# A change to a kernel

A Trainium2 kernel in Tile. Each change is traced through the code before it is run; then its result is given, and at the end why.

## The inputs

From the reference program:

~~~python
D_MODEL = 1024
BATCH = 1
SEQ = 256
DEPTH = 1
N_HEADS = 8
HEAD_DIM = D_MODEL // N_HEADS
ATTN_WIDTH = N_HEADS * HEAD_DIM
CONV_WIDTH = D_MODEL
CONV_KERNEL = 31
MOBA_BLOCK = 256
MOBA_TOPK = 3
Q_CHUNK = 64
D_FF = -(-8 * D_MODEL // (3 * 256)) * 256
EPS = 1e-6
IN_SPLITS = (CONV_WIDTH, CONV_WIDTH, ATTN_WIDTH, ATTN_WIDTH, ATTN_WIDTH, D_MODEL, D_MODEL)
IN_WIDTH = sum(IN_SPLITS)
kernel_name = 'hybrid_conformer_conv_moba_swiglu'
_first_inputs = setup_inputs
_narrow_inputs = setup_inputs
_drawn_inputs = setup_inputs
def setup_inputs(seed: int = 0) -> dict:
    key = jax.random.key(seed)
    ks = jax.random.split(key, 20)
    f32 = jnp.float32
    def nrm(k, shape, fan_in):
        return jax.random.normal(k, shape, f32) * (fan_in ** -0.5)
    def gain(k, shape):
        return 1.0 + 0.01 * jax.random.normal(k, shape, f32)
    def bias(k, shape):
        return 0.01 * jax.random.normal(k, shape, f32)
    return {
        'x': jax.random.normal(ks[0], (BATCH, SEQ, D_MODEL), f32),
        'norm1_g': gain(ks[1], (DEPTH, D_MODEL)),
        'w_in': nrm(ks[2], (DEPTH, D_MODEL, IN_WIDTH), D_MODEL),
        'dw_w': nrm(ks[3], (DEPTH, CONV_KERNEL, CONV_WIDTH), CONV_KERNEL),
        'dw_b': bias(ks[4], (DEPTH, CONV_WIDTH)),
        'conv_ln_g': gain(ks[5], (DEPTH, CONV_WIDTH)),
        'conv_ln_b': bias(ks[6], (DEPTH, CONV_WIDTH)),
        'w_conv_out': nrm(ks[7], (DEPTH, CONV_WIDTH, D_MODEL), CONV_WIDTH),
        'q_norm_g': gain(ks[8], (DEPTH, HEAD_DIM)),
        'k_norm_g': gain(ks[9], (DEPTH, HEAD_DIM)),
        'w_attn_out': nrm(ks[10], (DEPTH, ATTN_WIDTH, D_MODEL), ATTN_WIDTH),
        'w_out': nrm(ks[11], (DEPTH, D_MODEL, D_MODEL), D_MODEL),
        'norm2_g': gain(ks[12], (DEPTH, D_MODEL)),
        'w_ffn_gate': nrm(ks[13], (DEPTH, D_MODEL, D_FF), D_MODEL),
        'w_ffn_up': nrm(ks[14], (DEPTH, D_MODEL, D_FF), D_MODEL),
        'w_ffn_down': nrm(ks[15], (DEPTH, D_FF, D_MODEL), D_FF),
    }
def setup_inputs(seed=0):
    import zlib
    import numpy as np
    out = dict(_first_inputs(seed))
    spreads = {}
    factors = {'norm1_g': 8.0,
     'dw_b': 7.615,
     'conv_ln_g': 8.0,
     'conv_ln_b': 8.0,
     'q_norm_g': 8.0,
     'k_norm_g': 8.0,
     'norm2_g': 8.0}
    for name, (base, spread) in spreads.items():
        noise = np.random.default_rng([zlib.crc32(name.encode()), seed]).standard_normal(out[name].shape)
        drawn = base * np.exp(spread * noise) if base else spread * noise
        out[name] = __import__('jax').numpy.asarray(drawn.astype(out[name].dtype))
    for name, factor in factors.items():
        out[name] = (out[name] * factor).astype(out[name].dtype)
    return out
def setup_inputs(seed=0):
    out = dict(_narrow_inputs(seed))
    wider = {'dw_b': 4.81, 'conv_ln_g': 7.59, 'conv_ln_b': 7.52, 'norm2_g': 4.64}
    for name, times in wider.items():
        mean = out[name].mean()
        out[name] = (mean + times * (out[name] - mean)).astype(out[name].dtype)
    return out
def setup_inputs(seed=0):
    import zlib
    import numpy as np
    out = dict(_drawn_inputs(seed))
    spreads = {}
    factors = {}
    for name, (base, spread) in spreads.items():
        noise = np.random.default_rng([zlib.crc32(name.encode()), seed]).standard_normal(out[name].shape)
        drawn = base * np.exp(spread * noise) if base else spread * noise
        out[name] = __import__('jax').numpy.asarray(drawn.astype(out[name].dtype))
    for name, factor in factors.items():
        out[name] = (out[name] * factor).astype(out[name].dtype)
    return out
~~~

## The kernel

This version passes the check below. Lines that stand in the diff are not repeated here, as marked.

~~~python
from collections import defaultdict
from contextlib import ExitStack
import concourse.bass as bass
import concourse.tile as tile
from concourse import mybir
from concourse.masks import make_identity
from concourse._compat import with_exitstack
F32 = mybir.dt.float32
F32R = mybir.dt.float32r
BF16 = mybir.dt.bfloat16
AF = mybir.ActivationFunctionType
ALU = mybir.AluOpType
PSUM = bass.MemoryType.PSUM
P = 128
D = 1024
S = 256
T = S // P
H = 8
KC = 31
FF = 2816
KD = D // P
# ... lines 22 to 27 stand in the diff
C_DB, C_LG, C_LB, C_G2 = (KD * i for i in range(4))
# ... lines 29 to 85 stand in the diff
            at["dma"] += 1
    def on_pool(i):
        return POOL_FROM <= i < POOL_TO and i % POOL_EVERY == POOL_EVERY - 1
# ... lines 89 to 96 stand in the diff
                if i == 0:
                    split_x(part.start)
                nc.scalar.copy(hi[i][:, part, :], r[:, part, :])
                eng.tensor_sub(lo[i][:, part, :], r[:, part, :], hi[i][:, part, :].bitcast(F32))
            at["split"] += 1
    def pair(name):
        return (
# ... lines 104 to 133 stand in the diff
    nc.gpsimd.memset(mone, -1.0)
    dist = cst.tile([P, 3, P], F32, name="dist")
    for b, base in ((0, 0), (1, -P), (2, 0)):
        nc.gpsimd.iota(dist[:, b, :], pattern=[[1, P]], base=base, channel_multiplier=-1,
                       allow_small_or_imprecise_dtypes=True)
    for b in (0, 2):
        nc.gpsimd.affine_select(out=dist[:, b, :], in_=dist[:, b, :], compare_op=ALU.is_ge, fill=-BIG,
                                base=0, pattern=[[-1, P]], channel_multiplier=1)
# ... lines 142 to 183 stand in the diff
            load["turn"] += 1
            ch = live[load["turn"] % len(live)]
            conv_tap(ch)
# ... lines 187 to 231 stand in the diff
        for t in range(T):
            for j in range(2):
                nc.tensor.transpose(tr[:, t, j * P : (j + 1) * P], cacc[2 * p + j][:, t * P : (t + 1) * P], ident)
# ... lines 235 to 241 stand in the diff
            nc.vector.bn_aggr(mv[:, t, :], bst[:, t])
        rsqrt_mean(lr, mv[:, :, 1], 1, T)
        for t in range(T):
            nc.vector.tensor_scalar(yt[0][:, t, :], yt[0][:, t, :], mv[:, t, 0:1], lr[:, t : t + 1],
                                    op0=ALU.subtract, op1=ALU.mult)
    def norm_back(k2):
        if not yT:
            yT[0] = pair("y")
        yh, yl = yT[0]
        tr = bank(f"yb{k2}", 2, S)
        sl = sm.tile([P, 2, S], F32, tag="u", name=f"sl{k2}")
        for j in range(2):
            for t in range(T):
                nc.tensor.transpose(tr[:, j, t * P : (t + 1) * P],
                                    yt[0][:, t, (k2 + j) * P : (k2 + j + 1) * P], ident)
        for j in range(2):
            k = k2 + j
            nc.scalar.activation(sl[:, j, :], tr[:, j, :], AF.Silu, bias=prm[:, C_LB + k : C_LB + k + 1],
                                 scale=prm[:, C_LG + k : C_LG + k + 1])
        nc.scalar.copy(yh[:, k2 : k2 + 2, :], sl)
        nc.vector.tensor_sub(yl[:, k2 : k2 + 2, :], sl, yh[:, k2 : k2 + 2, :].bitcast(F32))
    vs = {}
    qk = {}
    def normed(name, b):
        def done(slot, acc):
            st = {}
            def squares(t):
                if t == 0:
# ... lines 270 to 283 stand in the diff
                o = qk[name, b]
                for h in range(4):
                    nc.scalar.activation(o[:, t, h * P : (h + 1) * P], acc[t][:, h * P : (h + 1) * P], AF.Copy,
                                         scale=st["m"][:, t, h : h + 1])
            late[slot + 1].append(lambda: squares(0))
            late[slot + 2].append(lambda: squares(1))
            late[slot + 2].append(root)
            late[slot + 3].append(lambda: scale(0))
            pre[slot + 4].append(lambda: scale(1))
        return done
    def v_done(b):
        def done(slot, acc):
# ... lines 296 to 306 stand in the diff
        vh = slice(h * P, (h + 1) * P)
        halves = ((0, slice(0, 1)), (1, slice(1, 3)))
        s = {}
        def turn():
            tq = bank(f"tq{h}", 4, P)
# ... lines 312 to 323 stand in the diff
            nc.tensor.matmul(s["sc"][:, 1:3, :], s["q"][:, P:], s["k"], start=True, stop=True)
            most()
        def most():
            s["nmx"] = sm.tile([P, T], F32, tag="nmx", name=f"nmx{h}")
            for t, b in halves:
                nc.vector.tensor_tensor_reduce(s["bias"][:, b, :], s["sc"][:, b, :], s["bias"][:, b, :], scale=-1.0,
# ... lines 330 to 336 stand in the diff
                                     accum_out=den[:, t : t + 1])
            nc.gpsimd.tensor_tensor(den, den, mone, op=ALU.pow)
        def divide():
            for t, b in halves:
                nc.scalar.activation(s["p"][:, b, :], s["p"][:, b, :], AF.Copy, scale=s["den"][:, t : t + 1])
        def turn_p():
# ... lines 343 to 349 stand in the diff
                aoT[0] = pair("ao")
            pv = bank(f"pv{h}", S)
            nc.tensor.matmul(pv, vs[0][:, 0, vh], s["pT"][:, 0:2, :], start=True, stop=False)
            nc.tensor.matmul(pv[:, P:], vs[0][:, 1, vh], s["pT"][:, 2, :], start=False, stop=True)
            nc.scalar.copy(aoT[0][0][:, h, :], pv)
            nc.vector.tensor_sub(aoT[0][1][:, h, :], pv, aoT[0][0][:, h, :].bitcast(F32))
        for i in (first, slot, slot + 4, slot + 5):
            busy[i] += 1
        pe_side[first] += 0.45
        pe_side[slot] += 0.65
        pe_side[slot + 4] += 0.35
        pe_side[slot + 5] += 0.65
        dve_side[slot] += 0.7
        dve_side[slot + 5] += 0.35
        jobs[first].append(turn)
        jobs[slot].append(score)
        pre[slot + 2].append(expo)
# ... lines 367 to 505 stand in the diff
    def between(i, part):
        if i == 0:
            load_x(part.start, part.stop)
            if part.stop == G:
                load_x(2, 4)
# ... lines 511 to 619 stand in the diff
    feed, args = {}, []
    for name, a in arrays.items():
# ... lines 622 to 629 stand in the diff
~~~

## The check

Each version is built for the chip and then run in the instruction-level simulator with its race detector on. The run must end, and the outputs must be finite and agree with the reference within bounds. A version can fail by a data race, a semaphore race, a deadlock, NaN or inf, wrong values, a read of memory that it has not written, or a refusal by the build. The simulator fills memory that was never written with NaN and refuses most reads of bytes that still belong to an earlier tile. Tile gives a tile its slot at its first write; tiles of one tag take their slots in the order in which the code first writes them, while other ready work may be reordered; a deadlock over slots is found when the kernel is built.

## Change 1, to the kernel above

~~~diff
--- before.py
+++ after.py
@@ -22,6 +22,7 @@
 KF = FF // P
 CW = 512
 G = 2
+U = 8
 EPS = 1e-6
 BIG = 1e30
 N_DW = KD * KC
@@ -29,57 +30,62 @@
 C_QG = 4 * KD
 C_KG = C_QG + 1
 C_DW = C_KG + 1
-N_PAR = C_DW + N_DW
+N_PAR = 384
 RAW_BUFS = 5
-POOL_FROM, POOL_TO = 12, 60
+POOL_FROM, POOL_TO = 10, 58
 POOL_EVERY = 2
-SPL_BUFS = 8
-AHEAD = 6
+SPL_BUFS = 7
+AHEAD = 5
+RAW_CONV = 3
+RAW_FF = 3
+N_FROM = 6
 HEAD_STEP = ((0, 3, 6, 9), (0, 3, 5, 7))
-SLOT = 2.6
-LOW_PART = 1.14
-TAP = 0.4
-TAP_ALONE = 0.53
+SLOT = 2.75
+LOW_PART = 1.28
+TAP = 0.39
+TAP_ALONE = 0.45
 LAG = 1.0
-REFILL = 2
 WARM = 8
 TABLE_SLOT = 57
-class Chunk:
-    def __init__(self, name, w, lhs, nk, done):
-        self.name, self.w, self.lhs, self.nk, self.done = name, w, lhs, nk, done
+class Rows:
+    def __init__(self, name, w, act, nk, done):
+        self.name, self.w, self.act, self.nk, self.done = name, w, act, nk, done
+        self.acc = None
+class Cols:
+    def __init__(self, name, w, act, nk, done):
+        self.name, self.w, self.act, self.nk, self.done = name, w, act, nk, done
         self.acc = None
 @with_exitstack
-def hybrid_block(ctx: ExitStack, tc: tile.TileContext, x, xT, par, w_in, w_co, w_ao, w_o, w_gu, w_dn, out):
+def hybrid_block(ctx: ExitStack, tc: tile.TileContext, xT, par, w_cv, w_qkv, w_g, w_co, w_ao, w_o, w_gu, w_dn, out):
     nc = tc.nc
-    cst = ctx.enter_context(tc.tile_pool(name="cst", bufs=1))
     wp = ctx.enter_context(tc.tile_pool(name="wp", bufs=1))
     t8 = ctx.enter_context(tc.tile_pool(name="t8", bufs=2))
+    cst = ctx.enter_context(tc.tile_pool(name="cst", bufs=1))
     sm = ctx.enter_context(tc.tile_pool(name="sm", bufs=2))
     ps = ctx.enter_context(tc.tile_pool(name="ps", bufs=1, space=PSUM))
     early = ctx.enter_context(ExitStack())
     ea = early.enter_context(tc.tile_pool(name="ea", bufs=1))
     ctx.enter_context(tc.manual_schedule())
     def bank(name, *shape):
-        return ps.tile([P, *shape], F32, tag="tr", bufs=2, name=name)
+        return ps.tile([P, *shape], F32, tag="tr", bufs=4, name=name)
     slots = []
     pre, jobs, post, late = (defaultdict(list) for _ in range(4))
     busy = defaultdict(int)
     pe_side, dve_side = defaultdict(float), defaultdict(float)
-    def add(*chunks):
-        n = chunks[0].nk // G
-        parts = [range(n)] if len(chunks) == 1 else [range(n // 2), range(n // 2, n)]
-        for part in parts:
-            for c in chunks:
-                slots.extend((c, g) for g in part)
+    def add(c):
+        n = c.nk // G if isinstance(c, Rows) else c.w.shape[0]
+        slots.extend((c, g) for g in range(n))
     raw, hi, lo = {}, {}, {}
     at = {"dma": 0, "split": 0}
+    def shape_of(i):
+        return (G, CW) if isinstance(slots[i][0], Rows) else (U, P)
     def parts(i):
-        return [slice(j, j + 1) for j in range(G)] if i < 3 else [slice(0, G)]
+        return [slice(j, j + 1) for j in range(G)] if i < 3 else [slice(None)]
     def stream_dma(upto):
         while at["dma"] < min(upto, len(slots)):
             i = at["dma"]
             c, g = slots[i]
-            raw[i] = wp.tile([P, G, CW], F32, tag="raw", bufs=RAW_BUFS, name=f"raw{i}")
+            raw[i] = wp.tile([P, *shape_of(i)], F32, tag="raw", bufs=RAW_BUFS, name=f"raw{i}")
             for part in parts(i):
                 nc.sync.dma_start(raw[i][:, part, :], c.w[g][:, part, :])
                 between(i, part)
@@ -89,8 +95,8 @@
     def stream_split(upto):
         while at["split"] < min(upto, len(slots)):
             i = at["split"]
-            hi[i] = wp.tile([P, G, CW], F32R, tag="whi", bufs=SPL_BUFS, name=f"whi{i}")
-            lo[i] = wp.tile([P, G, CW], F32R, tag="wlo", bufs=SPL_BUFS, name=f"wlo{i}")
+            hi[i] = wp.tile([P, *shape_of(i)], F32R, tag="whi", bufs=SPL_BUFS, name=f"whi{i}")
+            lo[i] = wp.tile([P, *shape_of(i)], F32R, tag="wlo", bufs=SPL_BUFS, name=f"wlo{i}")
             r = raw.pop(i)
             eng = nc.gpsimd if on_pool(i) else nc.vector
             for part in parts(i):
@@ -104,30 +110,41 @@
             t8.tile([P, KD, S], F32R, tag="t8h", name=name + "h"),
             t8.tile([P, KD, S], F32R, tag="t8l", name=name + "l"),
         )
-    def mm3(c, i, g, t, acc=None, cols=slice(0, CW), first=0, last=None):
-        xh, xl = c.lhs()
-        acc = c.acc[t] if acc is None else acc
-        last = c.nk - 1 if last is None else last
+    def mm_rows(c, i, g, t):
+        xh, xl = c.act()
         tok = slice(t * P, (t + 1) * P)
         for j in range(G):
             k = g * G + j
-            nc.tensor.matmul(acc, xh[:, k, tok], hi[i][:, j, cols], start=(k == first), stop=False)
-            nc.tensor.matmul(acc, xl[:, k, tok], hi[i][:, j, cols], start=False, stop=False)
-            nc.tensor.matmul(acc, xh[:, k, tok], lo[i][:, j, cols], start=False, stop=(k == last))
+            nc.tensor.matmul(c.acc[t], xh[:, k, tok], hi[i][:, j, :], start=(k == 0), stop=False)
+            nc.tensor.matmul(c.acc[t], xl[:, k, tok], hi[i][:, j, :], start=False, stop=False)
+            nc.tensor.matmul(c.acc[t], xh[:, k, tok], lo[i][:, j, :], start=False, stop=(k == c.nk - 1))
+    def mm_cols(c, i, g, units, slot):
+        xh, xl = c.act()
+        for u in units:
+            n, k = divmod(g * U + u, c.nk)
+            if k == 0:
+                c.acc = ps.tile([P, S], F32, tag="mm", bufs=4, name=f"{c.name}{n}")
+            nc.tensor.matmul(c.acc, hi[i][:, u, :], xh[:, k, :], start=(k == 0), stop=False)
+            nc.tensor.matmul(c.acc, hi[i][:, u, :], xl[:, k, :], start=False, stop=False)
+            nc.tensor.matmul(c.acc, lo[i][:, u, :], xh[:, k, :], start=False, stop=(k == c.nk - 1))
+            if k == c.nk - 1:
+                c.done(slot, n, c.acc)
     prm = cst.tile([P, N_PAR], F32, name="prm")
-    xt = ea.tile([P, KD, S + 1], F32, tag="vs", name="xt")
-    xs = cst.tile([P, T, D], F32, name="xs")
+    xt = cst.tile([P, KD, S], F32, name="xt")
+    g1 = cst.tile([P, KD], F32, name="g1")
     warm = cst.tile([P, CW], BF16, name="warm")
     nc.vector.memset(warm, 0.0)
     tiny = cst.tile([P, 1], F32, name="tiny")
     def load_table(func):
         nc.scalar.activation(tiny, warm[:, :1], func)
-    load_table(AF.Sigmoid)
+    load_table(AF.Tanh)
     wps = bank("wps", CW)
     for _ in range(WARM):
         nc.tensor.matmul(wps, warm[:, :P], warm, start=True, stop=True)
     ident = cst.tile([P, P], F32, name="ident")
     make_identity(nc, ident)
+    allone = cst.tile([P, P], F32, name="allone")
+    nc.gpsimd.memset(allone, 1.0)
     mhalf = cst.tile([P, 8], F32, name="mhalf")
     nc.gpsimd.memset(mhalf, -0.5)
     mone = cst.tile([P, T], F32, name="mone")
@@ -142,42 +159,86 @@
     def rsqrt_mean(o, ss, n, width):
         nc.gpsimd.tensor_scalar(o, ss, 1.0 / n, EPS, op0=ALU.mult, op1=ALU.add)
         nc.gpsimd.tensor_tensor(o, o, mhalf[:, :width], op=ALU.pow)
-    xg, aoT, yT, mT, hT = {}, {}, {}, {}, {}
+    xg, xn, aoT, yT, mT, hT, hn = {}, {}, {}, {}, {}, {}, {}
     rstd = cst.tile([P, T], F32, name="rstd")
-    rhalf = cst.tile([P, T], F32, name="rhalf")
-    rstd2 = cst.tile([P, T], F32, name="rstd2")
     gqs = cst.tile([P, 1], F32, name="gqs")
+    row = {}
     def r1(t):
         return rstd[:, t : t + 1]
-    cacc, ca = {}, {}
+    def row_norm(which, sq):
+        def sums():
+            ss = bank(f"ss{which}", T)
+            for t in range(T):
+                nc.tensor.matmul(ss[:, t : t + 1], sq[:, t * P : (t + 1) * P], allone[:, :1], start=True, stop=True)
+            nc.vector.tensor_scalar(rstd, ss, 1.0 / D, EPS, op0=ALU.mult, op1=ALU.add)
+            nc.gpsimd.tensor_tensor(rstd, rstd, mhalf[:, :T], op=ALU.pow)
+            row["d"] = sm.tile([P, S], F32, tag="diag", bufs=1, name=f"diag{which}")
+            for t in range(T):
+                nc.gpsimd.tensor_scalar_mul(row["d"][:, t * P : (t + 1) * P], ident, r1(t))
+        def spread():
+            rb = bank(f"rb{which}", S)
+            for t in range(T):
+                nc.tensor.matmul(rb[:, t * P : (t + 1) * P], allone, row["d"][:, t * P : (t + 1) * P],
+                                 start=True, stop=True)
+            row[which] = cst.tile([P, S], F32, tag="row", bufs=1, name=f"row{which}")
+            nc.scalar.copy(row[which], rb)
+        return sums, spread
+    def normalize(src, g, to, k2, which):
+        n = sm.tile([P, 2, S], F32, tag="u", name=f"n{which}{k2}")
+        ks = slice(k2, k2 + 2)
+        for j in range(2):
+            nc.vector.scalar_tensor_tensor(n[:, j, :], src[:, k2 + j, :], g(k2 + j), row[which],
+                                           op0=ALU.mult, op1=ALU.mult)
+        nc.scalar.copy(to[0][:, ks, :], n)
+        nc.vector.tensor_sub(to[1][:, ks, :], n, to[0][:, ks, :].bitcast(F32))
+    def g1_of(k):
+        return g1[:, k : k + 1]
+    def g2_of(k):
+        return prm[:, C_G2 + k : C_G2 + k + 1]
+    cin, cacc, th = {}, {}, {}
     yt = {}
     bst = sm.tile([P, T, 4, 6], F32, bufs=1, name="bst")
     mv = sm.tile([P, T, 2], F32, bufs=1, name="mv")
     lr = sm.tile([P, T], F32, bufs=1, name="lr")
-    chains = [{"j": None, "k": 0, "next": b} for b in range(2)]
+    chains = [{"j": None, "k": 0} for _ in range(2)]
+    ready, ended = [], set()
     load = {"pe": 0.0, "dve": 0.0, "turn": 0}
-    def clear(ch):
-        j = ch["next"]
-        cv = ch["cv"] = ps.tile([P, KC - 1 + S], F32, tag=f"cv{j % 2}", bufs=1, name=f"cv{j}")
-        nc.vector.memset(cv[:, : KC - 1], 0.0)
-    def refill(ch):
-        j, cv = ch["next"], ch["cv"]
-        for t in range(T):
-            nc.tensor.transpose(cv[:, KC - 1 + t * P : KC - 1 + (t + 1) * P],
-                                ca[j // 2][:, t, (j % 2) * P : (j % 2 + 1) * P], ident)
-        cacc[j] = ea.tile([P, S], F32, tag="cacc", bufs=4, name=f"cacc{j}")
-        ch["j"], ch["k"], ch["next"] = j, 0, j + 2
+    def conv_done(slot, n, acc):
+        j, up = divmod(n, 2)
+        scaled = j < RAW_CONV
+        def gate():
+            th[j] = sm.tile([P, S], F32, tag="e0", bufs=3, name=f"th{j}")
+            src = acc
+            if scaled:
+                src = sm.tile([P, S], F32, tag="e2", name=f"cg{j}")
+                nc.vector.tensor_mul(src, acc, row["x"])
+            nc.scalar.activation(th[j], src, AF.Tanh, scale=0.5)
+        def value():
+            src = acc
+            if scaled:
+                src = sm.tile([P, S], F32, tag="e2", name=f"cu{j}")
+                nc.vector.tensor_mul(src, acc, row["x"])
+            cin[j] = ea.tile([P, KC - 1 + S], F32, tag="cin", bufs=8, name=f"cin{j}")
+            nc.gpsimd.memset(cin[j][:, : KC - 1], 0.0)
+            nc.vector.scalar_tensor_tensor(cin[j][:, KC - 1 :], th[j], 1.0, src, op0=ALU.add, op1=ALU.mult)
+            ready.append(j)
+        (pre if not scaled else late)[slot + 1].append(value if up else gate)
+        dve_side[slot + 1] += (0.48 if up else 0.0) + (0.48 if scaled else 0.0)
     def conv_tap(ch):
         j, k = ch["j"], ch["k"]
         w = prm[:, C_DW + j * KC + k : C_DW + j * KC + k + 1]
-        src = ch["cv"][:, k : k + S]
+        src = cin[j][:, k : k + S]
         if k == 0:
+            cacc[j] = ea.tile([P, S], F32, tag="cacc", bufs=4, name=f"cacc{j}")
             nc.vector.tensor_scalar(cacc[j], src, w, prm[:, C_DB + j : C_DB + j + 1], op0=ALU.mult, op1=ALU.add)
         else:
             nc.vector.scalar_tensor_tensor(cacc[j], src, w, cacc[j], op0=ALU.mult, op1=ALU.add)
         ch["k"] += 1
     def run_taps(slot, until):
         while load["dve"] + TAP <= until:
+            for ch in chains:
+                if ch["j"] is None and ready:
+                    ch["j"], ch["k"] = ready.pop(0), 0
             live = [ch for ch in chains if ch["j"] is not None]
             if not live:
                 return
@@ -187,45 +248,20 @@
             load["dve"] += TAP if len(live) > 1 else TAP_ALONE
             if ch["k"] == KC:
                 j, ch["j"] = ch["j"], None
-                want_refill(slot, ch)
-                if j % 2:
-                    last = j == KD - 1
-                    at_ = slot + 3
+                ended.add(j)
+                if j ^ 1 in ended:
+                    last = len(ended) == KD
+                    at_ = slot + 2
                     while not last and busy[at_] > 1:
                         at_ += 1
                     busy[at_] += 1
-                    jobs[at_].append(lambda p=j // 2: norm_stats(p))
+                    jobs[at_].append(lambda p=j // 2, last=last: norm_stats(p, last))
                     pe_side[at_] += 0.45
                     dve_side[at_] += 0.7
                     if last:
                         for i in range(4):
                             (post if i % 2 else jobs)[at_ + 2 + i // 2].append(lambda i=i: norm_back(2 * i))
-    def want_refill(slot, ch):
-        j = ch["next"]
-        if j < KD and j // 2 in ca:
-            clear(ch)
-            slot += REFILL
-            post[slot].append(lambda: refill(ch))
-            pe_side[slot] += 0.25
-            dve_side[slot] += 0.1
-    def conv_done(p):
-        def done(slot, acc):
-            first = slot + (2 if p == 0 else 1)
-            def gate():
-                a = ea.tile([P, T, 256], F32, tag="ca", bufs=4, name=f"ca{p}")
-                for t in range(T):
-                    sg = sm.tile([P, 256], F32, tag="e0", name=f"csg{p}{t}")
-                    nc.scalar.activation(sg, acc[t][:, :256], AF.Sigmoid, scale=r1(t))
-                    nc.vector.scalar_tensor_tensor(a[:, t, :], acc[t][:, 256:], r1(t), sg, op0=ALU.mult, op1=ALU.mult)
-                ca[p] = a
-                for ch in chains:
-                    if ch["j"] is None and ch["next"] // 2 == p:
-                        clear(ch)
-                        (jobs[first + 2] if p == 0 else post[first]).append(lambda ch=ch: refill(ch))
-            pre[first].append(gate)
-            dve_side[first] += 0.8
-        return done
-    def norm_stats(p):
+    def norm_stats(p, last):
         if not yt:
             yt[0] = ea.tile([P, T, D], F32, tag="yt", name="yt")
         tr = bank(f"ytr{p}", T, 256)
@@ -235,7 +271,7 @@
         nc.scalar.copy(yt[0][:, :, p * 256 : (p + 1) * 256], tr)
         for t in range(T):
             nc.vector.bn_stats(bst[:, t, p, :], tr[:, t, :])
-        if p == KD // 2 - 1:
+        if last:
             norm_scale()
     def norm_scale():
         for t in range(T):
@@ -270,14 +306,12 @@
                     st["sq"] = sm.tile([P, T, 4], F32, tag="sq", name="sq")
                 sq = st["sq"]
                 for h in range(4):
-                    junk = sm.tile([P, P], F32, tag="junk", name="junk")
-                    nc.scalar.activation(junk, acc[t][:, h * P : (h + 1) * P], AF.Square, scale=r1(t),
+                    junk = ea.tile([P, P], F32, tag="junk", bufs=2, name="junk")
+                    nc.scalar.activation(junk, acc[t][:, h * P : (h + 1) * P], AF.Square,
                                          accum_out=sq[:, t, h : h + 1])
             def root():
                 m = st["m"] = sm.tile([P, T, 4], F32, tag="m", name="m")
                 rsqrt_mean(m.rearrange("p t h -> p (t h)"), st["sq"].rearrange("p t h -> p (t h)"), P, 8)
-                for t in range(T):
-                    nc.gpsimd.tensor_scalar_mul(m[:, t, :], m[:, t, :], r1(t))
             def scale(t):
                 if t == 0:
                     qk[name, b] = ea.tile([P, T, CW], F32, tag=name, name=f"{name}{b}")
@@ -296,11 +330,17 @@
             def evac(t):
                 if not vs:
                     vs[0] = ea.tile([P, T, D], F32, tag="vs", name="vs")
-                nc.scalar.activation(vs[0][:, t, b * CW : (b + 1) * CW], acc[t], AF.Copy, scale=r1(t))
-            late[slot + 1].append(lambda: evac(0))
-            late[slot + 2].append(lambda: evac(1))
+                nc.scalar.activation(vs[0][:, t, b * CW : (b + 1) * CW], acc[t], AF.Copy,
+                                     scale=1.0 if b else r1(t))
+            late[slot + 1 if b else N_FROM - 1].append(lambda: evac(0))
+            late[slot + 2 if b else N_FROM].append(lambda: evac(1))
+        return done
+    def k_done(b):
+        def done(slot, acc):
+            normed("k", b)(slot, acc)
             for i in range(4):
-                head(slot + 1 + i, slot + 2 + HEAD_STEP[b][i], 4 * b + i)
+                first = slot + 5 + i
+                head(first, first + 1 + (HEAD_STEP[b][i] - i), 4 * b + i)
         return done
     def head(first, slot, h):
         hs = slice((h % 4) * P, (h % 4 + 1) * P)
@@ -312,12 +352,12 @@
             for i, n in enumerate("qk"):
                 for t in range(T):
                     nc.tensor.transpose(tq[:, 2 * i + t, :], qk[n, h // 4][:, t, hs], ident)
-            s["q"] = sm.tile([P, S], F32, tag="qT", bufs=4, name=f"qT{h}")
-            s["k"] = sm.tile([P, S], F32, tag="kT", bufs=4, name=f"kT{h}")
+            s["q"] = ea.tile([P, S], F32, tag="qT", bufs=4, name=f"qT{h}")
+            s["k"] = ea.tile([P, S], F32, tag="kT", bufs=4, name=f"kT{h}")
             nc.scalar.activation(s["q"], tq[:, 0:2, :], AF.Copy, scale=gqs)
             nc.scalar.activation(s["k"], tq[:, 2:4, :], AF.Copy, scale=prm[:, C_KG : C_KG + 1])
         def score():
-            s["bias"] = sm.tile([P, 3, P], F32, tag="bias", name=f"bias{h}")
+            s["bias"] = ea.tile([P, 3, P], F32, tag="bias", bufs=2, name=f"bias{h}")
             nc.scalar.mul(s["bias"], dist, 2.0 ** (-8.0 * (h + 1) / H))
             s["sc"] = bank(f"sc{h}", 4, P)
             nc.tensor.matmul(s["sc"][:, 0, :], s["q"][:, :P], s["k"][:, :P], start=True, stop=True)
@@ -330,7 +370,7 @@
                                                scalar=3.0e38, op0=ALU.add, op1=ALU.min,
                                                accum_out=s["nmx"][:, t : t + 1])
         def expo():
-            p = s["p"] = sm.tile([P, 3, P], F32, tag="p", name=f"p{h}")
+            p = s["p"] = ea.tile([P, 3, P], F32, tag="p", bufs=2, name=f"p{h}")
             den = s["den"] = sm.tile([P, T], F32, tag="den", name=f"den{h}")
             for t, b in halves:
                 nc.scalar.activation(p[:, b, :], s["bias"][:, b, :], AF.Exp, bias=s["nmx"][:, t : t + 1], scale=-1.0,
@@ -343,7 +383,7 @@
             tp = bank(f"tp{h}", 4, P)
             for i in range(3):
                 nc.tensor.transpose(tp[:, i, :], s["p"][:, i, :], ident)
-            s["pT"] = sm.tile([P, 3, P], F32, tag="pT", name=f"pT{h}")
+            s["pT"] = ea.tile([P, 3, P], F32, tag="pT", bufs=2, name=f"pT{h}")
             nc.scalar.copy(s["pT"], tp[:, 0:3, :])
         def values():
             if not aoT:
@@ -367,139 +407,115 @@
         pre[slot + 3].append(divide)
         jobs[slot + 4].append(turn_p)
         jobs[slot + 5].append(values)
-    sgs = ea.tile([P, 2, T, D], F32, tag="sgs", name="sgs")
+    sgs = ea.tile([P, 2, KD, S], F32, tag="sgs", name="sgs")
     mg = sgs[:, 1]
-    def gate_done(i, b):
-        def done(slot, acc):
-            def evac():
-                for t in range(T):
-                    nc.scalar.activation(sgs[:, i, t, b * CW : (b + 1) * CW], acc[t], AF.Tanh,
-                                         scale=rhalf[:, t : t + 1])
-            pre[slot + 1].append(evac)
-        return done
-    def attn_done(b):
-        cols = slice(b * CW, (b + 1) * CW)
-        def done(slot, acc):
-            def evac():
-                for t in range(T):
-                    nc.vector.scalar_tensor_tensor(mg[:, t, cols], mg[:, t, cols], 1.0, acc[t],
-                                                   op0=ALU.add, op1=ALU.mult)
+    def gate_done(slot, n, acc):
+        i, j = divmod(n, KD)
+        pre[slot + 1].append(lambda: nc.scalar.activation(sgs[:, i, j, :], acc, AF.Tanh, scale=0.5))
+    def attn_done(slot, j, acc):
+        late[slot + 1].append(lambda: nc.vector.scalar_tensor_tensor(mg[:, j, :], mg[:, j, :], 1.0, acc,
+                                                                    op0=ALU.add, op1=ALU.mult))
+        dve_side[slot + 1] += 0.48
+    def merge_done(slot, j, acc):
+        def evac():
+            if not mT:
+                mT[0] = pair("m")
+            mh, ml = mT[0]
+            u = sm.tile([P, S], F32, tag="e1", name=f"u{j}")
+            nc.vector.scalar_tensor_tensor(u, sgs[:, 0, j, :], 1.0, acc, op0=ALU.add, op1=ALU.mult)
+            nc.vector.tensor_add(u, mg[:, j, :], u)
+            nc.scalar.activation(mh[:, j, :], u, AF.Copy, scale=0.5)
+            nc.vector.scalar_tensor_tensor(ml[:, j, :], u, 0.5, mh[:, j, :].bitcast(F32),
+                                           op0=ALU.mult, op1=ALU.subtract)
+        pre[slot + 1].append(evac)
+    s2 = cst.tile([P, S], F32, name="s2")
+    def out_done(slot, j, acc):
+        def evac():
+            if not hT:
+                hT[0] = pair("h")
+            hh, hl = hT[0]
+            nc.vector.tensor_add(xt[:, j, :], xt[:, j, :], acc)
+            nc.scalar.activation(hh[:, j, :], xt[:, j, :], AF.Copy, scale=g2_of(j))
+            nc.vector.scalar_tensor_tensor(hl[:, j, :], xt[:, j, :], g2_of(j), hh[:, j, :].bitcast(F32),
+                                           op0=ALU.mult, op1=ALU.subtract)
+        def squares():
+            sq = s2 if j == 0 else sm.tile([P, S], F32, tag="e2", name=f"hsq{j}")
+            nc.scalar.activation(sq, xt[:, j, :], AF.Square)
+            if j:
+                nc.vector.tensor_add(s2, s2, sq)
+        pre[slot + 1].append(evac)
+        pre[slot + 1].append(squares)
+        if j == KD - 1:
+            sums, spread = row_norm("h", s2)
+            post[slot + 1].append(sums)
+            post[slot + 2].append(spread)
+            hn[0] = None
+            for i in range(KD // 2):
+                late[slot + 3 + i].append(lambda i=i: norm_h(i))
+    def norm_h(i):
+        if hn[0] is None:
+            hn[0] = pair("hn")
+        normalize(xt, g2_of, hn[0], 2 * i, "h")
+    ff, fs = {}, {}
+    def ffn_done(slot, n, acc):
+        j, up = divmod(n, 2)
+        scaled = j < RAW_FF
+        def gate():
+            src = acc
+            if scaled:
+                src = sm.tile([P, S], F32, tag="e2", name=f"fg{j}")
+                nc.vector.tensor_mul(src, acc, row["h"])
+            fs[j] = sm.tile([P, S], F32, tag="e0", bufs=3, name=f"fs{j}")
+            nc.scalar.activation(fs[j], src, AF.Silu)
+        def value():
+            if not ff:
+                early.close()
+                late_pool = ctx.enter_context(tc.tile_pool(name="ff", bufs=1))
+                ff[0] = (late_pool.tile([P, KF, S], F32R, name="fh"), late_pool.tile([P, KF, S], F32R, name="fl"))
+            fh, fl = ff[0]
+            src = acc
+            if scaled:
+                src = sm.tile([P, S], F32, tag="e2", name=f"fu{j}")
+                nc.vector.tensor_mul(src, acc, row["h"])
+            f = sm.tile([P, S], F32, tag="e1", name=f"f{j}")
+            nc.vector.tensor_mul(f, src, fs[j])
+            nc.scalar.copy(fh[:, j, :], f)
+            nc.vector.tensor_sub(fl[:, j, :], f, fh[:, j, :].bitcast(F32))
+        step = 3 if scaled and j == 0 else 1
+        late[slot + step].append(value if up else gate)
+    def down_done(slot, j, acc):
+        def evac():
+            o = sm.tile([P, S], F32, tag="e2", name=f"o{j}")
+            nc.vector.tensor_add(o, acc, xt[:, j, :])
+            nc.sync.dma_start(out[j * P : (j + 1) * P, :], o)
+        if slot == len(slots) - 1:
+            ends.append(evac)
+        else:
             late[slot + 1].append(evac)
-        return done
-    def merge_done(b):
-        cols = slice(b * CW, (b + 1) * CW)
-        def done(slot, acc):
-            def evac():
-                for t in range(T):
-                    u = sm.tile([P, CW], F32, tag="u", name=f"u{b}{t}")
-                    nc.vector.scalar_tensor_tensor(u, sgs[:, 0, t, cols], 1.0, acc[t], op0=ALU.add, op1=ALU.mult)
-                    nc.vector.tensor_add(mg[:, t, cols], mg[:, t, cols], u)
-            def turn():
-                if not mT:
-                    mT[0] = pair("m")
-                mh, ml = mT[0]
-                for k2 in (4 * b, 4 * b + 2):
-                    tr = bank(f"mtr{k2}", 2, S)
-                    for j in range(2):
-                        for t in range(T):
-                            nc.tensor.transpose(tr[:, j, t * P : (t + 1) * P],
-                                                mg[:, t, (k2 + j) * P : (k2 + j + 1) * P], ident)
-                    nc.scalar.activation(mh[:, k2 : k2 + 2, :], tr, AF.Copy, scale=0.5)
-                    nc.vector.scalar_tensor_tensor(ml[:, k2 : k2 + 2, :], tr, 0.5, mh[:, k2 : k2 + 2, :].bitcast(F32),
-                                                   op0=ALU.mult, op1=ALU.subtract)
-            pre[slot + 1].append(evac)
-            jobs[slot + 2].append(turn)
-        return done
-    s2 = sm.tile([P, T, 2], F32, bufs=1, name="s2")
-    def out_done(b):
-        cols = slice(b * CW, (b + 1) * CW)
-        def done(slot, acc):
-            def evac():
-                for t in range(T):
-                    nc.vector.tensor_add(xs[:, t, cols], xs[:, t, cols], acc[t])
-            def turn():
-                if not hT:
-                    hT[0] = pair("h")
-                hh, hl = hT[0]
-                for k2 in (4 * b, 4 * b + 2):
-                    tr = bank(f"htr{k2}", 2, S)
-                    for j in range(2):
-                        for t in range(T):
-                            nc.tensor.transpose(tr[:, j, t * P : (t + 1) * P],
-                                                xs[:, t, (k2 + j) * P : (k2 + j + 1) * P], ident)
-                    for j in range(2):
-                        k = k2 + j
-                        g = prm[:, C_G2 + k : C_G2 + k + 1]
-                        nc.scalar.activation(hh[:, k, :], tr[:, j, :], AF.Copy, scale=g)
-                        nc.vector.scalar_tensor_tensor(hl[:, k, :], tr[:, j, :], g, hh[:, k, :].bitcast(F32),
-                                                       op0=ALU.mult, op1=ALU.subtract)
-            def squares():
-                for t in range(T):
-                    junk = sm.tile([P, CW], F32, tag="u", name="junk2")
-                    nc.scalar.activation(junk, xs[:, t, cols], AF.Square, accum_out=s2[:, t, b : b + 1])
-                if b:
-                    nc.vector.tensor_add(rstd2, s2[:, :, 0], s2[:, :, 1])
-                    rsqrt_mean(rstd2, rstd2, D, T)
-            pre[slot + 1].append(evac)
-            jobs[slot + 2].append(turn)
-            late[slot + 2].append(squares)
-        return done
-    ff = {}
-    def ffn_done(c):
-        def done(slot, acc):
-            f = {}
-            def gate():
-                for t in range(T):
-                    r = rstd2[:, t : t + 1]
-                    sg = sm.tile([P, 256], F32, tag="e0", name=f"fs{c}{t}")
-                    nc.scalar.activation(sg, acc[t][:, :256], AF.Silu, scale=r)
-                    f[t] = sm.tile([P, 256], F32, tag="e1", name=f"f{c}{t}")
-                    nc.vector.scalar_tensor_tensor(f[t], acc[t][:, 256:], r, sg, op0=ALU.mult, op1=ALU.mult)
-            def turn():
-                if not ff:
-                    early.close()
-                    late_pool = ctx.enter_context(tc.tile_pool(name="ff", bufs=1))
-                    ff[0] = (late_pool.tile([P, KF, S], F32R, name="fh"), late_pool.tile([P, KF, S], F32R, name="fl"))
-                fh, fl = ff[0]
-                k2 = slice(2 * c, 2 * c + 2)
-                tr = bank(f"ftr{c}", 2, S)
-                for j in range(2):
-                    for t in range(T):
-                        nc.tensor.transpose(tr[:, j, t * P : (t + 1) * P], f[t][:, j * P : (j + 1) * P], ident)
-                nc.scalar.copy(fh[:, k2, :], tr)
-                nc.vector.tensor_sub(fl[:, k2, :], tr, fh[:, k2, :].bitcast(F32))
-            pre[slot + 1].append(gate)
-            jobs[slot + 2].append(turn)
-        return done
-    def store(b, t, acc, cols=slice(0, CW)):
-        to = slice(b * CW + cols.start, b * CW + cols.stop)
-        o = sm.tile([P, cols.stop - cols.start], F32, tag="u", name=f"o{b}{t}{cols.start}")
-        nc.vector.tensor_add(o, acc, xs[:, t, to])
-        nc.sync.dma_start(out[t * P : (t + 1) * P, to], o)
-    def down_done(b):
-        def done(slot, acc):
-            if b == 0:
-                late[slot + 1].append(lambda: [store(b, t, acc[t]) for t in range(T)])
-        return done
-    for p in range(KD // 2):
-        add(Chunk(f"conv{p}", w_in[p], lambda: xg[0], KD, conv_done(p)))
-    for b in range(2):
-        add(Chunk(f"q{b}", w_in[4 + b], lambda: xg[0], KD, normed("q", b)))
-        add(Chunk(f"k{b}", w_in[6 + b], lambda: xg[0], KD, normed("k", b)))
-        add(Chunk(f"v{b}", w_in[8 + b], lambda: xg[0], KD, v_done(b)))
-    for i in range(2):
-        for b in range(2):
-            add(Chunk(f"g{i}{b}", w_in[10 + 2 * i + b], lambda: xg[0], KD, gate_done(i, b)))
-    for b in range(2):
-        add(Chunk(f"ao{b}", w_ao[b], lambda: aoT[0], KD, attn_done(b)))
-    add(*(Chunk(f"co{b}", w_co[b], lambda: yT[0], KD, merge_done(b)) for b in range(2)))
-    add(*(Chunk(f"wo{b}", w_o[b], lambda: mT[0], KD, out_done(b)) for b in range(2)))
-    ffn = [Chunk(f"gu{c}", w_gu[c], lambda: hT[0], KD, ffn_done(c)) for c in range(FF // 256)]
-    add(*ffn[:2])
-    for c in ffn[2:]:
-        add(c)
-    for b in range(2):
-        add(Chunk(f"dn{b}", w_dn[b], lambda: ff[0], KF, down_done(b)))
+    ends = []
+    def by_x(early_):
+        return lambda: xg[0] if early_ else xn[0]
+    def qkv(name, b, done):
+        add(Rows(f"{name}{b}", w_qkv[2 * "qkv".index(name) + b], by_x(name == "v" and b == 0), KD, done))
+    qkv("v", 0, v_done(0))
+    conv_slot = len(slots)
+    class Conv(Cols):
+        pass
+    conv = Conv("conv", w_cv, None, KD, conv_done)
+    add(conv)
+    qkv("q", 0, normed("q", 0))
+    qkv("k", 0, k_done(0))
+    qkv("v", 1, v_done(1))
+    qkv("q", 1, normed("q", 1))
+    qkv("k", 1, k_done(1))
+    add(Cols("g", w_g, by_x(False), KD, gate_done))
+    add(Cols("ao", w_ao, lambda: aoT[0], KD, attn_done))
+    add(Cols("co", w_co, lambda: yT[0], KD, merge_done))
+    add(Cols("wo", w_o, lambda: mT[0], KD, out_done))
+    gu = Cols("gu", w_gu, None, KD, ffn_done)
+    gu_slot = len(slots)
+    add(gu)
+    add(Cols("dn", w_dn, lambda: ff[0], KF, down_done))
     xg[0] = pair("xg")
     def load_x(k0, k1):
         nc.sync.dma_start(xt[:, k0:k1, :], xT[:, k0:k1, :])
@@ -511,109 +527,112 @@
         elif i < KD // 2 - 1 and part.stop == G:
             load_x(2 * i + 2, 2 * i + 4)
     def split_x(k):
-        g = xt[:, k, S:]
-        nc.scalar.activation(xg[0][0][:, k, :], xt[:, k, :S], AF.Copy, scale=g)
-        nc.vector.scalar_tensor_tensor(xg[0][1][:, k, :], xt[:, k, :S], g, xg[0][0][:, k, :].bitcast(F32),
+        nc.scalar.activation(xg[0][0][:, k, :], xt[:, k, :], AF.Copy, scale=g1_of(k))
+        nc.vector.scalar_tensor_tensor(xg[0][1][:, k, :], xt[:, k, :], g1_of(k), xg[0][0][:, k, :].bitcast(F32),
                                        op0=ALU.mult, op1=ALU.subtract)
+    nc.scalar.dma_start(g1, par[:, N_PAR : N_PAR + KD])
     stream_dma(AHEAD)
-    sq = ea.tile([P, 2, S], F32, tag="yt", name="sq0")
+    sq1 = ea.tile([P, 2, S], F32, tag="yt", name="sq1")
     def square(q):
         if q == 0:
-            nc.scalar.activation(sq, xt[:, :2, :S], AF.Square)
+            nc.scalar.activation(sq1, xt[:, :2, :], AF.Square)
             return
         s = sm.tile([P, 2, S], F32, tag="u", name=f"xsq{q}")
-        nc.scalar.activation(s, xt[:, 2 * q : 2 * q + 2, :S], AF.Square)
-        nc.gpsimd.tensor_add(sq, sq, s)
+        nc.scalar.activation(s, xt[:, 2 * q : 2 * q + 2, :], AF.Square)
+        nc.vector.tensor_add(sq1, sq1, s)
         if q == KD // 2 - 1:
-            nc.gpsimd.tensor_add(sq[:, 0, :], sq[:, 0, :], sq[:, 1, :])
-    for i in range(6):
+            nc.vector.tensor_add(sq1[:, 0, :], sq1[:, 0, :], sq1[:, 1, :])
+    for i in range(AHEAD):
         stream_split(i + 1)
         for k in (2 * i + 2, 2 * i + 3):
             if k < KD:
                 split_x(k)
-        if i >= 2:
-            square(i - 2)
-    ones = cst.tile([P, 1], F32, name="ones")
-    nc.gpsimd.memset(ones, 1.0)
-    def first_norm():
-        ss = bank("ss", T)
-        for t in range(T):
-            nc.tensor.matmul(ss[:, t : t + 1], sq[:, 0, t * P : (t + 1) * P], ones, start=True, stop=True)
-        nc.vector.tensor_scalar(rstd, ss, 1.0 / D, EPS, op0=ALU.mult, op1=ALU.add)
-        nc.gpsimd.tensor_tensor(rstd, rstd, mhalf[:, :T], op=ALU.pow)
-        nc.gpsimd.tensor_scalar_mul(rhalf, rstd, 0.5)
+        if i >= 1:
+            square(i - 1)
+    sums, spread = row_norm("x", sq1[:, 0, :])
+    post[2].append(sums)
+    jobs[4].append(spread)
+    def norm_x(i):
+        if not xn:
+            xn[0] = pair("xn")
+        normalize(xt, g1_of, xn[0], 2 * i, "x")
+    for i in range(KD // 2):
+        late[4 + i].append(lambda i=i: norm_x(i))
+    def halve():
+        nc.gpsimd.tensor_scalar_mul(prm[:, C_DW : C_DW + N_DW], prm[:, C_DW : C_DW + N_DW], 0.5)
         nc.gpsimd.tensor_scalar_mul(gqs, prm[:, C_QG : C_QG + 1], float(P) ** -0.5)
-    post[4].append(first_norm)
-    late[0].append(lambda: nc.scalar.dma_start(prm, par))
-    late[16].append(lambda: nc.scalar.dma_start(xs, x.rearrange("(t p) d -> p t d", p=P)))
+    late[0].append(lambda: nc.scalar.dma_start(prm, par[:, :N_PAR]))
+    late[3].append(halve)
     late[TABLE_SLOT].append(lambda: load_table(AF.Silu))
     n = len(slots)
-    tail = 3
-    split_k = KF - tail * G
     for slot, (c, g) in enumerate(slots):
+        if c is conv:
+            c.act = by_x((slot - conv_slot) // 2 < RAW_CONV)
+        elif c is gu:
+            c.act = (lambda: hT[0]) if (slot - gu_slot) // 2 < RAW_FF else (lambda: hn[0])
         for job in pre.pop(slot, ()):
             job()
-        if g == 0:
+        rows = isinstance(c, Rows)
+        if rows and g == 0:
             c.acc = [ps.tile([P, CW], F32, tag="mm", bufs=4, name=f"{c.name}_{t}") for t in range(T)]
-        if slot < n - tail:
-            mm3(c, slot, g, 0)
+        if rows:
+            mm_rows(c, slot, g, 0)
+        else:
+            mm_cols(c, slot, g, range(U // 2), slot)
         stream_dma(slot + AHEAD + RAW_BUFS)
         stream_split(slot + AHEAD)
         for job in jobs.pop(slot, ()):
             job()
-        if slot < n - tail:
-            mm3(c, slot, g, 1, last=split_k - 1 if c is slots[-1][0] else None)
-            if slot == n - tail - 1:
-                nc.vector.tensor_add(xs[:, 1, D - CW :], xs[:, 1, D - CW :], c.acc[1])
-            for job in post.pop(slot, ()):
-                job()
-        elif slot == n - 1:
-            for i in range(tail):
-                mm3(c, n - tail + i, g - tail + 1 + i, 0)
-            store(1, 0, c.acc[0])
-            for part in range(2):
-                cols = slice(part * CW // 2, (part + 1) * CW // 2)
-                end = bank(f"end{part}", CW // 2)
-                for i in range(tail):
-                    mm3(c, n - tail + i, g - tail + 1 + i, 1, end, cols, first=split_k)
-                store(1, 1, end, cols)
+        if rows:
+            mm_rows(c, slot, g, 1)
+        else:
+            mm_cols(c, slot, g, range(U // 2, U), slot)
+        for job in post.pop(slot, ()):
+            job()
         load["pe"] += SLOT + pe_side.get(slot, 0.0)
-        load["dve"] = max(load["dve"], load["pe"] - SLOT) + (0.0 if on_pool(slot + AHEAD) else LOW_PART) + dve_side.get(slot, 0.0)
+        load["dve"] = (max(load["dve"], load["pe"] - SLOT) + (0.0 if on_pool(slot + AHEAD) else LOW_PART)
+                       + dve_side.get(slot, 0.0))
         for job in late.pop(slot, ()):
             job()
         run_taps(slot, load["pe"] + LAG)
-        if g == c.nk // G - 1:
+        if rows and g == c.nk // G - 1:
             c.done(slot, c.acc)
+    for job in ends:
+        job()
     assert not (pre or jobs or post or late)
 def kernel(**inputs):
     import numpy as np
     import concourse.bacc as bacc
     from concourse.bass_utils import run_bass_kernel_spmd
+    def rows(w):
+        k, n = w.shape
+        return w.reshape(k // (G * P), G, P, n // CW, CW).transpose(3, 0, 2, 1, 4)
     def cols(w):
         k, n = w.shape
-        return w.reshape(k // (G * P), G, P, n // CW, CW).transpose(3, 0, 2, 1, 4)
+        w = w.reshape(k // P, P, n // P, P).transpose(2, 0, 1, 3)
+        return w.reshape(-1, U, P, P).transpose(0, 2, 1, 3)
+    def twos(a, b):
+        k, n = a.shape
+        return np.stack([a.reshape(k, n // P, P), b.reshape(k, n // P, P)], axis=2).reshape(k, 2 * n)
     def vec(v):
         return v.reshape(-1, P).T
     i = {name: np.asarray(a) for name, a in inputs.items()}
-    x = i["x"].reshape(S, D)
-    gate, up = i["w_ffn_gate"][0], i["w_ffn_up"][0]
-    gu = np.stack([gate.reshape(D, FF // 256, 256), up.reshape(D, FF // 256, 256)], axis=2).reshape(D, 2 * FF)
     dw = i["dw_w"][0].reshape(KC, KD, P).transpose(2, 1, 0).reshape(P, N_DW)
     par = np.concatenate([vec(i[n][0]) for n in (
         "dw_b", "conv_ln_g", "conv_ln_b", "norm2_g", "q_norm_g", "k_norm_g")] + [dw], axis=1)
+    par = np.concatenate([par, np.zeros((P, N_PAR - par.shape[1]), par.dtype), vec(i["norm1_g"][0])], axis=1)
     w_in = i["w_in"][0]
-    cu, cg = (w_in[:, j * D : (j + 1) * D].reshape(D, KD // 2, 256) for j in range(2))
-    conv = np.stack([cg, cu], axis=2).reshape(D, 2 * D)
-    w_in = np.concatenate([conv, w_in[:, 2 * D :]], axis=1)
+    cu, cg, q, k, v, gc, ga = (w_in[:, j * D : (j + 1) * D] for j in range(7))
     arrays = {
-        "x": x,
-        "xT": np.concatenate([x.T, i["norm1_g"].reshape(D, 1)], axis=1).reshape(KD, P, S + 1).transpose(1, 0, 2),
+        "xT": i["x"].reshape(S, D).T.reshape(KD, P, S).transpose(1, 0, 2),
         "par": par,
-        "w_in": cols(w_in),
+        "w_cv": cols(twos(cg, cu)),
+        "w_qkv": rows(np.concatenate([q, k, v], axis=1)),
+        "w_g": cols(np.concatenate([gc, ga], axis=1)),
         "w_co": cols(i["w_conv_out"][0]),
         "w_ao": cols(i["w_attn_out"][0]),
         "w_o": cols(i["w_out"][0]),
-        "w_gu": cols(gu),
+        "w_gu": cols(twos(i["w_ffn_gate"][0], i["w_ffn_up"][0])),
         "w_dn": cols(i["w_ffn_down"][0]),
     }
     nc = bacc.Bacc("TRN2", target_bir_lowering=False, num_devices=1)
@@ -622,8 +641,8 @@
         a = np.ascontiguousarray(a)
         feed[f"in_{name}"] = a
         args.append(nc.dram_tensor(f"in_{name}", a.shape, mybir.dt.from_np(a.dtype), kind="ExternalInput").ap())
-    o = nc.dram_tensor("out_0", (S, D), F32, kind="ExternalOutput").ap()
+    o = nc.dram_tensor("out_0", (D, S), F32, kind="ExternalOutput").ap()
     with tile.TileContext(nc) as tc:
         hybrid_block(tc, *args, o)
     r = run_bass_kernel_spmd(nc, [feed], core_ids=[0])
-    return r.results[0]["out_0"].reshape(1, S, D)
+    return np.ascontiguousarray(r.results[0]["out_0"].T).reshape(1, S, D)
~~~

### Trace

**1. The diff in order.**
- Constants: `U = 8`, `AHEAD = 5`, `SPL_BUFS = 7`, `RAW_CONV = RAW_FF = 3`, `N_FROM = 6`.
- `Chunk` splits into `Rows` (tokens on partitions) and `Cols` (features on partitions).
- PSUM tag "tr" goes from two banks to four; tag "mm" keeps four.
- `mm3` becomes `mm_rows`/`mm_cols`; the latter calls `c.done` at the last `k`.
- `prm` is padded to 384, and `g1` is new. `xt` moves to `cst`; `xs` is gone.
- `row_norm`/`normalize` add `row`, `diag` and the pair `xn`.
- Conv: `cv` in PSUM becomes `cin` in SBUF (tag "cin", 8 buffers), with queue `ready`.
- Heads: now started by `k_done` instead of `v_done`; several tags move to `ea`.
- Gates, ao, co, wo, gu and dn all become `Cols`, with the pair `hn` new.
- The stream order, the tail and the host layouts are rewritten, and the output is transposed.

**2. Slot numbers.** A `Rows` takes 8/2 = 4 slots, and a `Cols` takes `c.w.shape[0]`.
- `w_cv`: 16 column blocks × 8 k = 128 units, /8 = 16 slots. `w_g` also takes 16. `w_ao`, `w_co` and `w_o` take 8 each.
- `w_gu`: 44 × 8 / 8 = 44. `w_dn`: 8 × 22 / 8 = 22.

Hence v0 0–3, conv 4–19, q0 20–23, k0 24–27, v1 28–31, q1 32–35, k1 36–39, g 40–55, ao 56–63, co 64–71, wo 72–79, gu 80–123, dn 124–145. With eight units per slot and `nk` = 8, each slot up to gu is exactly one output block, so `(slot - conv_slot) // 2` equals `j` in `conv_done`.

**3. PSUM and SBUF space.** Four "tr" plus four "mm" banks make eight, each tile at most 2 KiB. SBUF bytes per partition:
- `wp`: 5 × 4096 + 14 × 4096 = 77824
- `t8`: 32768
- `cst`: 15552, counting small tiles as 32
- `sm`: u 4096, e0 3072, e1 2048, e2 2048, diag 1024, small ones about 512, in all 12800
- `ea`: vs 8192, yt 8192, sgs 16384, cin 8 × 1152 = 9216, cacc 4096, junk 1024, q and k 8192, qT and kT 8192, bias, p and pT 9216, in all 72704

The total is 211648. The Trainium skill's SBUF page gives about 208 KiB usable, so the visible tiles fit with about 1,200 to spare. The later `ff` pool is 45056, less than the closed `ea`.

**4. Is `xn` ready in time?** `sums` runs at post[2], after `square(3)` in the prologue. `spread` runs at jobs[4], and `norm_x` at late[4] to late[7]. Conv blocks with `j < 3` read `xg` in slots 4–9; `j = 3` starts at slot 10 with `xn`. The scaled blocks multiply by `row["x"]` at late[5] or later, after jobs[4] wrote it. `tensor_mul(src, acc, row["x"])` has one PSUM input, which VectorE allows.

**5. Do the "mm" banks rotate without a cycle?** v0 takes two banks, evacuated at late[5] and late[6]; conv n=0 and n=1 take the others. n=2 at slot 6 needs the first bank (late[5]), n=3 at slot 7 the second (late[6]), and n=4 at slot 8 the bank read at late[5]. In gu, `step` = 3 holds n=0 until late[83], and n=4 needs its bank in slot 84. Every reader precedes the next writer.

**6. Could the `t8` pairs deadlock?** First writes come in the order xg, xn, ao, y, m, h, hn, two slots each.
- ao follows xg, which is last read in slot 9.
- y follows xn, last read in slot 55. Taps: 13 are issued by slot 8 with `dve` at 25.73. The other 235 cost about 92, and splits, conv evacuations, heads and statistics bring the sum to about 158.5 near slot 51, where `pe + LAG` is also about 158.5. So the conv ends near slot 51 or 52, `norm_stats` falls about two slots later, and `norm_back` starts near slot 55. There the ScalarE write of y waits only for matmuls of slot 55, whose splits and bank were already issued.
- y's last part then comes near slot 57, before co at 64.
- m is first written at pre[65], after ao's slot 63. h at pre[73] follows y's slot 71. hn at late[82] follows m's slot 79.

No cycle appears.

**7. When are the heads done?** `k_done` does `first = slot + 5 + i` and `head(first, first + 1 + (HEAD_STEP[b][i] - i), 4 * b + i)`, so a head's slot is `slot + 6 + HEAD_STEP[b][i]`.
- b = 0: `done` at slot 27, heads at 33, 36, 39, 42, `values` at `jobs[slot + 5]` = 38, 41, 44, 47.
- b = 1: `done` at slot 39, heads at 45, 48, 50, 52, `values` at 50, 53, 55 and 57.

In the version before, `slot + 2 + HEAD_STEP` from slot 39 gave 48 for the last head and `values` at 53. The new offset moves it four slots later.

**8. Does ao read head 7 before slot 57?** `add(Cols("ao", w_ao, lambda: aoT[0], KD, attn_done))` starts at slot 56. There `mm_cols(c, slot, g, range(U // 2), slot)` multiplies k = 0..3, jobs[56] run, then `range(U // 2, U)` multiplies k = 4..7. For k = 7 it reads `xh[:, 7, :]` and `xl[:, 7, :]`. Their only writers are `nc.scalar.copy(aoT[0][0][:, h, :], pv)` and the `tensor_sub` after it with h = 7, run in jobs[57].

Could a dependency delay the read? Tile derives dependencies from the order in which the accesses are traced; a later write can be held behind this read, but the read cannot be held for a write not yet traced. PE also issues head 7's `pv` matmuls after slot 56's matmuls. Head 6's write at jobs[55] is in time. Slot 57's second half is in time too, so only block n = 0 is affected.

**9. What lies in those bytes?** `aoT` took its slot at head 0's write in slot 38, reusing `xg`'s buffers. Columns of h = 7 have had no write under `aoT`, so they still hold xg's k = 7 data. The read is of another tile's bytes, which the simulator refuses.

**10. Remaining places.** hn is complete by late[85], and gu with `j >= 3` starts at slot 86. `prm` is loaded at late[0], `halve` runs at late[3], and the first tap comes at slot 6. q1's scale at late[38] follows head 3's turn at jobs[35], so tag "q" with one buffer is safe. Host `cols` yields [block, P, U, P], matching `raw`.

**11. Weighing.** Space, banks and pair rotation hold on the printed lines. The slot 56 read of head 7 precedes its write in slot 57 on every schedule. The forecast is a refused read of stale bytes, met in the simulator at the first ao block.

Verdict before the run: it reads memory that it has not written, or goes out of bounds (chance of passing: 6 in 100).

### Result

The version read memory that it had not written, or went out of bounds.

~~~text
RuntimeError: Attempt to read data for sbuf tensor aoh_1541 (id: 250) accessed memory that's potentially conflicting with
  - xgh_119 (line 110, id: 23)
~~~

## Trying a fix

Steps 8 and 9 found this fault: "aoh_1541" is the high half of `aoT`, and "xgh_119" is the earlier tile whose bytes its column 7 still holds in slot 56. While ao starts at slot 56, a repair must put head 7's `values` no later than jobs[56]; moving only that head leaves ao's stream alone.

~~~diff
--- before.py
+++ after.py
@@ -40,5 +40,5 @@
 RAW_FF = 3
 N_FROM = 6
-HEAD_STEP = ((0, 3, 6, 9), (0, 3, 5, 7))
+HEAD_STEP = ((0, 3, 6, 9), (0, 3, 5, 6))
 SLOT = 2.75
 LOW_PART = 1.28
~~~

Head 7 now scores at 51 and runs `values` in jobs[56], before the second half of slot 56 reads k = 7. Its reuse of head 5's two-buffer tiles stays ordered: bias is last read at pre[50], p at jobs[52], pT at jobs[53]. SBUF does not grow. The modelled loads shift by one slot, so the taps could end slightly later, with room before slot 64. The main risk is a later fault that this stop hid. Chance of passing: 82 in 100.

The patched version passed the check.

The run confirms that with head 7 scored in slot 51 the read is in order and no later fault stops the check; the patched version was not run on a chip. The patch cures the fault and keeps the stream order of the change. It gives up one slot of spacing between heads 6 and 7 and leaves no slack: `values` sits in jobs[56], directly before the half that reads it. The run does not show when the taps ended.

## Why change 1 failed

The deciding rule comes from the code and the message: a read waits only for writes traced before it, so a producer must be traced ahead of its reader, down to the half of the slot.

In the kernel before the change, heads were started by `v_done` with `slot + 2 + HEAD_STEP`. From slot 39 that put the last `values` in slot 53, three slots before ao. The change anchored the heads to `k_done` with `slot + 6`, and k1, which ended in slot 35 before, now ends in slot 39, where v1 ended before, because v1 stands ahead of q1 and k1. So that margin was lost.

A chip would be harmed: in the k = 7 terms of ao block 0 PE would multiply the weights by leftover `xg` data and give wrong sums, by the code's order; not run there.

The trace in hindsight. The forecast before the first run was right. Steps 7 to 9 decided it, and the message's two tiles fit them, though the message names no column. The failing result did not reach the later streams, but the patched version's pass agrees with steps 3 to 6 on space, banks and pair rotation. It does not measure step 6's estimate of where the taps end. Step 10's order for tag "q" still holds in the patched version, since head 3 and q1 keep their slots.

To carry over. When streamed stages are reordered or a job's slot offset is re-anchored, recompute the slot of the last producer job and compare it with the first slot whose matmuls read that column, including which half of the slot reads it.
